# A change to a kernel

A Trainium2 kernel in raw Bass. Each change is traced through the code before it is run; then its result is given, and at the end why.

## The inputs

From the reference program:

~~~python
D_MODEL = 1024
BATCH = 1
SEQ = 512
DEPTH = 2
HEAD_DIM = 64
ROPE_THETA = 10000.0
NORM_EPS = 1e-6
BLOCK = 128
A_HEADS = 6
IDX_HEADS = 8
IDX_DIM = 64
TOPK_MAX = 256
B_GROUPS = ((128, 1), (512, 4), (2048, 16))
B_HEADS_PER_GROUP = 4
B_HEADS = B_HEADS_PER_GROUP * len(B_GROUPS)
C_HEADS = 8
C_KV_HEADS = 2
C_WINDOW = 128
N_BRANCHES = 3
D_FF = 4 * D_MODEL
IN_WIDTHS = (A_HEADS * HEAD_DIM, HEAD_DIM, HEAD_DIM,
             IDX_HEADS * IDX_DIM, IDX_DIM, IDX_HEADS,
             B_HEADS * HEAD_DIM, B_HEADS * HEAD_DIM, B_HEADS * HEAD_DIM,
             C_HEADS * HEAD_DIM, C_KV_HEADS * HEAD_DIM, C_KV_HEADS * HEAD_DIM,
             N_BRANCHES * D_MODEL)
IN_WIDTH = sum(IN_WIDTHS)
SB_HEADS = 4
MLA_HEADS = 4
RWKV_HEADS = 8
SB_WIDTH = SB_HEADS * HEAD_DIM
MLA_WIDTH = MLA_HEADS * HEAD_DIM
RWKV_WIDTH = RWKV_HEADS * HEAD_DIM
MIX_WIDTH = SB_WIDTH + MLA_WIDTH + RWKV_WIDTH
MLA_Q_LORA = 192
MLA_KV_LORA = 128
MLA_NOPE_DIM = 64
MLA_ROPE_DIM = 32
def setup_inputs(seed=0):
    out = dict(first_inputs(seed))
    for name, value in second_inputs(seed + 1).items():
        if name != "x":
            out[name + "_2"] = value
    return out
def setup_inputs(seed=0):
    import zlib
    import numpy as np
    out = dict(_drawn_inputs(seed))
    spreads = {}
    factors = {'idx_k_norm': 3.262,
     'sinks': 8.0,
     'mla_q_norm_2': 8.0,
     'mla_kv_norm_2': 8.0,
     'rwkv_w2_2': 3.809,
     'rwkv_a0_2': 6.695,
     'rwkv_gn_g_2': 8.0,
     'rwkv_gn_b_2': 8.0,
     'ffn_conv_b_2': 8.0}
    for name, (base, spread) in spreads.items():
        noise = np.random.default_rng([zlib.crc32(name.encode()), seed]).standard_normal(out[name].shape)
        drawn = base * np.exp(spread * noise) if base else spread * noise
        out[name] = __import__('jax').numpy.asarray(drawn.astype(out[name].dtype))
    for name, factor in factors.items():
        out[name] = (out[name] * factor).astype(out[name].dtype)
    return out
~~~

## The kernel

This version passes the check below. Parts that the changes do not touch are left out, as marked.

~~~python
from contextlib import ExitStack
import numpy as np
import concourse.bass as bass
from concourse import mybir
F32 = mybir.dt.float32
F32R = mybir.dt.float32r
I32 = mybir.dt.int32
ALU = mybir.AluOpType
ACT = mybir.ActivationFunctionType
AX_X = mybir.AxisListType.X
P = 128
L = 512
D = 1024
DC = D // P
TB = L // P
DEPTH = 2
# ... lines 17 to 29 left out
ROOM = 53208
# ... lines 31 to 41 left out
N_P1 = 33
C1_INV, C1_SIGN, C1_ID, C1_ONE, C1_BLK, C1_CAUSAL, C1_WIN, C1_DIL = 0, 1, 2, 130, 258, 386, 514, 770
C1_DIL16 = C1_DIL + 4 * L
N_C1 = C1_DIL16 + 2 * P
# ... lines 46 to 70 left out
    def up(self, instruction, by=1):
        instruction.then_inc(self.sem, by)
        self.n += by
        return self.sem, self.base + self.n
class Banks:
    def __init__(self, start=0, count=8):
        self.fills, self.at, self.next, self.count = [start] * 8, {}, 0, count
# ... lines 78 to 81 left out
        self.at[name] = (b, self.fills[b], 0)
    def plan_body(self, names, times):
        at = []
        before = list(self.fills)
# ... lines 86 to 94 left out
def build(nc, d, debug=False, stop=None):
    ctx = ExitStack()
    with ctx:
        sems = []
        def sem(name):
            x = ctx.enter_context(nc.semaphore(name))
            sems.append(x)
            return x
        def sb(name, shape, dt=F32):
            return ctx.enter_context(nc.sbuf_tensor(name, shape, dt))
        def place(name, at, *shape, dt=F32):
            n = int(np.prod(shape))
            assert at >= 0 and at + n <= ROOM
            return nc.alloc_sbuf_tensor_at(name, [P, *shape], dt, offset=BASE + 4 * at)
        h = place("h", 0, DC, L)
        cst = place("cst", 4096, 4800)
        prm = place("prm", 8896, 200)
        small = place("small", 9096, 64)
        ctx.enter_context(nc.sbuf_tensor("fence", [P, ROOM], F32))
        ps = ctx.enter_context(nc.psum_tensor("ps", [P, 8, L], F32))
        SHARED = ("rope_arg", "rope_sin", "squared", "root", "normed", "o_kept", "h_ready", "mixed", "w_hi", "w_lo",
                  "sq_used", "u_hi", "u_lo", "m_hi", "ahead", "ln_out", "spread", "turned", "part_hi", "part_lo", "next_hi",
                  "next_lo", "kept_prm", "u_lo_dve")
        EVEN = ("row_min", "exped", "den_ready", "scaled", "scaled_dve", "first_hi", "hidden_kept", "slab_used", "relu_kept", "hid_sq", "q_kept",
# ... lines 119 to 123 left out
        sets = []
        for turn, names in enumerate((SHARED + EVEN, SHARED + ODD)):
            sems = []
            own = [sem(f"{n}_{turn}") for n in ("act_own", "dve_own", "loaded")]
# ... lines 128 to 133 stand in the diff
            nums = [x.num for x in sems]
            assert sorted(nums) == list(range(min(nums), max(nums) + 1))
            sems, full, read, landed, S, act_own, dve_own, loaded = sets[1 if sems is sets[0][0] else 0]
            nc.gpsimd.sem_clear(range(min(nums), max(nums) + 1))
        ident = cst[:, C1_ID:C1_ID + P]
        ones = cst[:, C1_ONE:C1_ONE + P]
        blk = cst[:, C1_BLK:C1_BLK + P]
        causal = cst[:, C1_CAUSAL:C1_CAUSAL + P]
# ... lines 142 to 145 left out
        cos, sin = place("cos", 52184, L)[:, :], place("sin", 52696, L)[:, :]
# ... lines 147 to 154 left out
        def weight_room(tag, at, raws, width=2048, split_at=None):
            raw = place(f"raw_{tag}", at, raws, width)
            hi_at, lo_at = split_at or (at + raws * width, at + (raws + 2) * width)
            hi, lo = place(f"w_hi_{tag}", hi_at, 2, width, dt=F32R), place(f"w_lo_{tag}", lo_at, 2, width, dt=F32R)
# ... lines 159 to 163 left out
        def fetch_ahead(sy, raw, w, k, width):
            for j in range(2):
                sy.dma_start(raw[:, j, 0:width], w[bass.ds(layer, 1), k + j, :, 0:width].rearrange("a p c -> p (a c)"))\
                  .then_inc(S["ahead"], 16)
            sy.wait_ge(S["ahead"], 32)
# ... lines 169 to 172 left out
        def come_ahead(sy):
            for j in range(2):
                sy.sem_inc(landed[j], 16)
        def bank_to_fill(pe, jobs, name, it=None):
# ... lines 177 to 182 left out
        def bank_filled(eng, jobs, name, it=None):
            b, n, per = jobs.at[name]
            eng.wait_ge(full[b], it * per + n if per else n)
            return b
        def read_of(jobs, name, it=None):
# ... lines 188 to 210 left out
        def square_adds(pool, total, sq, count=DC - 1):
# ... lines 212 to 217 left out
        def token_root(act, jobs, name):
            act.wait_ge(*read_of(jobs, name))
            nc.scalar.activation(token_cols, token_cols, ACT.Sqrt).then_inc(S["root"], 1)
        def token_inverse(dve, jobs, name, own, roots=1, eps=1e-6):
            b = bank_filled(dve, jobs, name)
            nc.vector.tensor_scalar(token_cols, ps[:, b, 0:2 * TB:2], 1.0 / D, eps, ALU.mult, ALU.add).then_inc(read[b], 1)
            dve.wait_ge(S["root"], roots)
            dve.wait_ge(*own.up(nc.vector.reciprocal(token_cols, token_cols)))
            nc.vector.tensor_copy(flat[:, :, :], token_cols.unsqueeze(2).to_broadcast([P, TB, P])).then_inc(S["spread"], 1)
# ... lines 227 to 234 left out
        def apply_and_low(dve, gain):
            for c in range(DC):
                nc.vector.scalar_tensor_tensor(normed[:, c, :], h[:, c, :], prm[:, gain + c:gain + c + 1], RSTD, ALU.mult, ALU.mult)\
                  .then_inc(S["normed"], 1)
# ... lines 239 to 248 stand in the diff
        def wait_low(pe, c):
            pe.wait_ge(S["u_lo_dve" if c % 2 else "u_lo"], c // 2 + 1)
        def norm_root(act, jobs, name, r):
            act.wait_ge(*read_of(jobs, name))
            nc.scalar.activation(r, r, ACT.Sqrt).then_inc(S["root"], 1)
# ... lines 254 to 258 left out
        def norm_apply(dve, gain, r, x, dst=None, lo=False):
            for c in range(DC):
                if c >= 4 and dst is None:
                    dve.wait_ge(S["u_lo"], c - 3)
                nc.vector.scalar_tensor_tensor(x[:, c % 4, :] if dst is None else dst[:, c, :], h[:, c, :],
                                               prm[:, gain + c:gain + c + 1], r, ALU.mult, ALU.mult)\
# ... lines 265 to 269 left out
        def split_u_hi(act, x):
            for c in range(DC):
                act.wait_ge(S["normed"], c + 1)
                nc.scalar.activation(u_hi[:, c, :], x[:, c % 4, :], ACT.Copy).then_inc(S["u_hi"], 1)
        def lo_chunk(eng, x, c):
            eng.wait_ge(S["u_hi"], c + 1)
            eng.tensor_tensor(u_lo[:, c, :], x[:, c % 4, :], u_hi[:, c, :].bitcast(F32), ALU.subtract).then_inc(S["u_lo"], 1)
# ... lines 277 to 279 left out
        def split_w_hi(act, W, k, count, width=2048):
            raw, hi, lo = W
            nc.scalar.activation(hi[:, k % 2, 0:width], raw[:, k % raw.shape[1], 0:width], ACT.Copy).then_inc(S["w_hi"], 1)
        def split_w_lo(dve, W, k, count, width=2048):
            raw, hi, lo = W
            dve.wait_ge(S["w_hi"], count)
            nc.vector.tensor_tensor(lo[:, k % 2, 0:width], raw[:, k % raw.shape[1], 0:width],
                                    hi[:, k % 2, 0:width].bitcast(F32), ALU.subtract).then_inc(S["w_lo"], 1)
# ... lines 288 to 300 left out
        def dense_tile(pe, jobs, name, W, k, half, first_wait=None, it=None, x=None, first=0):
            b = bank_to_fill(pe, jobs, name, it)
            x_hi, x_lo = (u_hi, u_lo) if x is None else x
            w_hi, w_lo = (w[:, k % 2, 0:2048].rearrange("p (k c) -> p k c", c=256)[:, :, half * P:(half + 1) * P]
# ... lines 305 to 311 left out
        SLABS = (0, S1_V, S1_V + 3, 2, 3, 4, 12, 1, 5, 6, 7, 8, 9, 10, 11, S1_V + 1, S1_V + 2)
        SHARED_TILE = {T_IK: T_AK, T_CK: T_CK + 1}
        V_WIDTH = (2 * 256 - 56, 2 * 256)
        WA_raw, WA_lo = place("raw_a", 19912, 4, 2048), place("w_lo_a", 19912, 4, 2048, dt=F32R)
# ... lines 316 to 321 stand in the diff
            of = lambda k: d["w1"][layer:layer + 1, k, :, 0:2048].rearrange("a p (k c) -> p (a k) c", c=256)
            if k >= S1_V:
                first = i if i % 2 else i - 1
                to = WA_raw[:, i % 4, :].rearrange("p (k c) -> p k c", c=512)
                rows = slice((i - first) * DC // 2, (i - first + 1) * DC // 2)
                return [(to[:, :, 256 * e:256 * (e + 1)], of(SLABS[first + e])[:, rows, :]) for e in range(2)]
            shared = [(t, o) for t, o in SHARED_TILE.items() if t // 2 == k]
            if not shared:
                return [(to, of(k))]
            t, o = shared[0]
            a, b = t % 2 * P + HD, o % 2 * P
            at = [(slice(0, a), k, slice(0, a)), (slice(a, a + HD), o // 2, slice(b, b + HD)), (slice(a + HD, 256), k, slice(a + HD, 256))]
            return [(to[:, :, x], of(j)[:, :, y]) for x, j, y in at if x.start < x.stop]
        AHEAD_DMAS = 1 + sum(len(w1_pieces(0, i)) for i in range(AHEAD))
        def fetch_next(sy, layer):
            sy.dma_start(prm[:, 0:N_P1], d["prm1"][layer:layer + 1].rearrange("a p c -> p (a c)")).then_inc(S["ahead"], 16)
            for i in range(AHEAD):
                for to, of in w1_pieces(layer, i):
                    sy.dma_start(to, of).then_inc(S["ahead"], 16)
        def next_hi(act, i):
            act.wait_ge(S["ahead"], 16 * AHEAD_DMAS)
            nc.scalar.activation(WA_hi[:, i, :], WA_raw[:, i, :], ACT.Copy).then_inc(S["next_hi"], 1)
        def next_lo(dve, i):
            dve.wait_ge(S["next_hi"], i + 1)
            nc.vector.tensor_tensor(WA_lo[:, i, :], WA_raw[:, i, :], WA_hi[:, i, :].bitcast(F32), ALU.subtract)\
              .then_inc(S["next_lo"], 1)
# ... lines 348 to 352 left out
        def fetch_next2(sy, layer, room):
            sy.wait_ge(S["kept_prm"], 1)
            sy.dma_start(prm[:, 0:N_P2], d["prm2"][layer:layer + 1].rearrange("a p c -> p (a c)")).then_inc(S["ahead"], 16)
            sy.wait_ge(*room)
            for i in range(AHEAD):
                to = WP_raw[:, i, :].rearrange("p (k c) -> p k c", c=256)
                cols = lambda k, at, n: (d["w2"][layer:layer + 1, k, :, 0:2048]
                                         .rearrange("a p (k c) -> p (a k) c", c=256)[:, :, at:at + n])
                if SLABS2[i] == T2_CQ // 2:
                    sy.dma_start(to[:, :, 0:SWAP_TO], cols(T2_CQ // 2, 0, SWAP_TO)).then_inc(S["ahead"], 16)
                    sy.dma_start(to[:, :, SWAP_TO:256], cols(T2_KRS // 2, SWAP_AT, RD)).then_inc(S["ahead"], 16)
                else:
                    sy.dma_start(to, cols(SLABS2[i], 0, 256)).then_inc(S["ahead"], 16)
        def next_hi2(act, i):
            act.wait_ge(S["ahead"], 16 * (AHEAD + 2))
            nc.scalar.activation(WP_hi[:, i, :], WP_raw[:, i, :], ACT.Copy).then_inc(S["next_hi"], 1)
        def next_lo2(dve, i):
            dve.wait_ge(S["next_hi"], i + 1)
            nc.vector.tensor_tensor(WP_lo[:, i, :], WP_raw[:, i, :], WP_hi[:, i, :].bitcast(F32), ALU.subtract)\
              .then_inc(S["next_lo"], 1)
        def last_in(jobs, bank):
            return max((n, name) for name, (b, n, _) in jobs.at.items() if b == bank)[1]
        jobs = Banks()
        jobs.plan("sum")
        with nc.Block() as block:
            @block.sync
# ... lines 379 to 399 stand in the diff
                dve.wait_ge(landed[0], 32)
                inv2pi, magic = float(np.float32(1 / (2 * np.pi))), 12582912.0
                c1 = 6.28125
                c2 = float(np.float32(2 * np.pi - c1))
# ... lines 404 to 406 left out
                t = own.up(nc.vector.tensor_scalar(ikn, swp[:, 1, :], cst[:, C1_INV:C1_INV + 1], None, ALU.mult))
                dve.wait_ge(*t)
                for dst, quarter in ((sin, 0.0), (cos, 0.25)):
# ... lines 410 to 413 left out
                    t = own.up(nc.vector.tensor_scalar(iksq, iksq, magic, None, ALU.subtract))
# ... lines 415 to 418 left out
                    dve.wait_ge(*t)
                    t = own.up(nc.vector.scalar_tensor_tensor(dst, iksq, -c3, dst, ALU.mult, ALU.add))
                    dve.wait_ge(*t)
                    t = own.up(nc.vector.tensor_scalar(dst, dst, float(np.float32(quarter * 2 * np.pi)), 3.1415925,
# ... lines 423 to 446 stand in the diff
            of_slab = lambda k: [t for t in (2 * k, 2 * k + 1) if k < S1_V and t < N_QK and t not in SHARED_TILE.values()]
            TILES = [t for k in SLABS for t in of_slab(k)]
            INDEX = [(b, hp) for b in range(1, TB) for hp in range(IDX_HEADS // 2)]
            INDEX_AT = [4 + i for i in range(len(INDEX))]
# ... lines 451 to 454 left out
            def landings(i):
                return 16 * sum(1 if j < AHEAD else len(w1_pieces(0, j)) for j in range(i % 4, i + 1, 4))
            jobs = Banks(count=6)
            halves = ps[:, 6:8, :]
            for i, k in enumerate(SLABS):
# ... lines 460 to 464 left out
                for t in of_slab(k):
                    jobs.plan(("t", t))
                    n = TILES.index(t)
                    if n in INDEX_AT:
                        b, hp = INDEX[INDEX_AT.index(n)]
                        for e in range(2):
# ... lines 471 to 476 stand in the diff
                    pe.wait_ge(S["slab_lo"], i - FULL_LO + 1)
            def split_a_hi(act, jobs, i):
                if i < len(SLABS):
                    act.wait_ge(landed[i % 4], landings(i))
                    if i - 3 == VPAIR[0]:
                        act.wait_ge(S["v_half"], 1)
                    elif i >= 3:
# ... lines 484 to 489 stand in the diff
                   .then_inc(done, 1)
            with nc.Block() as block:
                @block.sync
                def _(sy, jobs=jobs):
                    come_ahead(sy)
                    for i, k in list(enumerate(SLABS))[AHEAD:]:
                        if i >= 4:
                            b, n, _ = jobs.at[last_of(i - 4)]
# ... lines 498 to 503 stand in the diff
                        bs = [bank_to_fill(pe, jobs, ("t", t)) for t in ts]
                        tiles = [(ps[:, b, :], *(w.rearrange("p (k c) -> p k c", c=256)[:, :, t % 2 * P:(t % 2 + 1) * P]
                                                 for w in (WA_hi[:, i % 3, :], WA_lo[:, i % 4, :]))) for b, t in zip(bs, ts)]
# ... lines 507 to 514 left out
                    def values(i, s):
                        for kh in range(2):
                            slab_ready(pe, i + kh)
                            w_hi, w_lo = (w.rearrange("p (k c) -> p k c", c=512)[:, :, 0:V_WIDTH[s]]
                                          for w in (WA_hi[:, (i + kh) % 3, :], WA_lo[:, (i + kh) % 4, :]))
                            for tb in range(TB):
                                b = bank_to_fill(pe, jobs, ("v", s, tb)) if kh == 0 else jobs.at["v", s, tb][0]
                                tok = slice(tb, L, TB) if s == 1 else slice(tb * P, (tb + 1) * P)
# ... lines 523 to 534 left out
                    def index(b, hp):
                        if b == 1:
                            pe.wait_ge(S["roped"], 1 + TILES.index(T_IQ + hp))
                        for e in range(2):
                            bank = bank_to_fill(pe, jobs, ("index", b, 2 * hp + e))
                            r = slice(HD * e, HD * e + HD)
# ... lines 541 to 551 left out
                                tile(i, t)
                            n = TILES.index(t)
                            if n in INDEX_AT:
                                index(*INDEX[INDEX_AT.index(n)])
# ... lines 556 to 562 stand in the diff
                        if i >= 2:
                            act.wait_ge(S["roped"], i - 1)
                        for q in range(4):
                            o = q ^ 1
                            nc.scalar.activation(halves[32 * q:32 * q + 32, i % 2, :], src[32 * o:32 * o + 32, :],
                                                 ACT.Copy).then_inc(S["swapped"], 1)
# ... lines 569 to 576 left out
                    for i, k in enumerate(SLABS):
                        if i in VPAIR:
# ... lines 579 to 584 left out
                            for tb in range(TB):
                                b = bank_filled(act, jobs, ("v", s, tb))
                                if s == 1:
                                    nc.scalar.activation(bv[:, tb, 256:768], ps[:, b, :], ACT.Copy).then_inc(read[b], 1)
                                else:
                                    at = 256
                                    nc.scalar.activation(bv[:, tb, 0:256], ps[:, b, 0:256], ACT.Copy)
                                    nc.scalar.activation(av[:, tb, :], ps[:, b, at:at + HD], ACT.Copy)
                                    nc.scalar.activation(cv[:, tb, :], ps[:, b, at + HD:at + 3 * HD], ACT.Copy)
                                    nc.scalar.activation(iw[:, tb, :], ps[:, b, at + 3 * HD:at + 3 * HD + IDX_HEADS], ACT.Copy,
# ... lines 595 to 608 left out
                                if n - 1 in INDEX_AT:
                                    index(*INDEX[INDEX_AT.index(n - 1)])
                            split_a_hi(act, jobs, i + 3)
                @block.gpsimd
# ... lines 613 to 624 stand in the diff
                    nc.vector.tensor_copy(ikn, ps[:, b, :]).then_inc(read[b], 1)
                    def rope(i, t, src, done):
                        dve.wait_ge(S["swapped"], 4 * (i + 1))
                        nc.vector.tensor_tensor(qk[:, t, :], src, cos, ALU.mult).then_inc(*done[:2])
                        dve.wait_ge(*own.up(nc.vector.tensor_tensor(halves[:, i % 2, :], halves[:, i % 2, :], sin, ALU.mult)))
                        dve.wait_ge(done[0], done[2])
                        if t in SHARED_TILE:
                            lower, upper = slice(0, HD), slice(HD, P)
                            for to, row, frm in ((SHARED_TILE[t], upper, upper), (SHARED_TILE[t], lower, upper), (t, upper, lower)):
                                dve.wait_ge(*own.up(nc.vector.tensor_tensor(qk[row, to, :], qk[frm, t, :], halves[frm, i % 2, :],
# ... lines 635 to 663 left out
                    def topk():
                        for b in range(1, TB):
                            row = score[:, b - 1, 0:(b + 1) * P]
                            for _ in range(TOPK // 8):
                                yield b
                                dve.wait_ge(*own.up(nc.vector.max(out=small[:, 32:40], in_=row)))
                                dve.wait_ge(*own.up(nc.vector.match_replace(out=row, in_to_replace=small[:, 32:40],
# ... lines 671 to 727 left out
            def half(hd):
# ... lines 729 to 736 left out
            def turn_done(eng, jobs, k):
                bank, n, _ = jobs.at["pt", k, len(turned(k)) - 1]
                eng.wait_ge(full[bank], n)
            with nc.Block() as block:
                @block.sync
                def _(sy, jobs=jobs):
                    last_b = max(k for k, unit in enumerate(units) if unit[0] == "B")
                    for e in range(2):
                        bank, n, _ = jobs.at["logits", last_b, 1, e]
                        sy.wait_ge(full[bank], n)
                    fetch_ahead(sy, WC[0], d["w1"], S1_MERGE, SLOT)
# ... lines 748 to 817 left out
                def pt_copy(eng, jobs, k, part):
                    bank = bank_filled(eng, jobs, ("pt", k, part))
                    if k >= 2:
                        b, m, _ = jobs.at["o", k - 2]
                        eng.wait_ge(full[b], m)
# ... lines 823 to 827 left out
                def _(act, jobs=jobs):
                    for s0, s1, s2, s3, s4 in steps():
# ... lines 830 to 838 left out
                        if s4 is not None:
# ... lines 840 to 842 left out
                            nc.scalar.activation(o_hi[:, tile, cols], ps[:, bank, 0:P], ACT.Copy).then_inc(S["o_kept"], 1)
                        if s2 == len(units) - 4:
                            act.wait_ge(S["ahead"], 32)
                            nc.scalar.activation(WC[1][:, 0, 0:FIRST], WC[0][:, 0, 0:FIRST], ACT.Copy).then_inc(S["first_hi"], 1)
                        if s2 is not None and not pt_by_dve(s2):
                            for part in range(len(turned(s2))):
                                bank, dst, src = pt_copy(act, jobs, s2, part)
                                nc.scalar.activation(dst, src, ACT.Copy).then_inc(read[bank], 1)
                @block.gpsimd
                def _(pool, jobs=jobs):
                    for k, unit in enumerate(units):
                        if k in BY_DVE:
                            continue
                        x, w = exps(k)
                        pool.wait_ge(S["den_ready"], k + 1)
                        before = [j for j in range(k) if units[j][0] == "B"]
                        if unit[0] == "B" and len(before) >= 2:
                            turn_done(pool, jobs, before[-2])
                        for e in range(2):
                            dst, src = (wide[:, wide_at(k), e, :], ident) if unit[0] == "B" else (x[:, e, 0:w], x[:, e, 0:w])
                            nc.gpsimd.tensor_scalar(dst, src, per_unit(INV_AT, k)[:, e:e + 1], None, ALU.mult)\
                              .then_inc(S["scaled"], 1)
                @block.vector
                def _(dve, jobs=jobs):
                    own = Signal(dve_own)
                    dve.wait_ge(*own.up(nc.vector.tensor_scalar(prm[:, P1_NSINK:P1_NSINK + C_HEADS],
                                                                prm[:, P1_SINK:P1_SINK + C_HEADS], -1.0, None, ALU.mult)))
                    for s0, s1, s2, s3, s4 in steps():
                        if s0 is not None:
# ... lines 872 to 898 left out
                            elif br == "C":
                                sink = slice(2 * j, 2 * j + 2)
                                dve.wait_ge(*own.up(nc.vector.tensor_tensor(mn, part0, prm[:, P1_NSINK:P1_NSINK + C_HEADS][:, sink],
# ... lines 902 to 906 left out
                        if s4 is not None:
# ... lines 908 to 911 left out
                            nc.vector.tensor_tensor(o_lo[:, tile, cols], ps[:, bank, 0:P], o_hi[:, tile, cols].bitcast(F32),
                                                    ALU.subtract).then_inc(read[bank], 1)
# ... lines 914 to 917 left out
                        if s1 is not None:
# ... lines 919 to 930 left out
                            if k == len(units) - 1:
                                dve.wait_ge(S["first_hi"], 1)
# ... lines 933 to 947 left out
            with nc.Block() as block:
                @block.sync
                def _(sy, jobs=jobs):
                    def fetch(k, j):
                        sy.dma_start(WC[0][:, j, :], d["w1"][bass.ds(layer, 1), bass.ds(k, 1)].rearrange("a b p c -> p (a b c)"))\
                          .then_inc(landed[j], 16)
                    banks_counted(sy)
                    come_ahead(sy)
                    with sy.Fori(1, N_C // 2) as it:
                        for j in range(2):
                            sy.wait_ge(S["w_lo"], it * 2 + (j - 1))
                            fetch(it * 2 + (S1_MERGE + j), j)
                    sy.wait_ge(S["w_lo"], N_C)
                    fetch_ahead(sy, WF[0], d["w1"], S1_UP, 2048)
# ... lines 962 to 995 left out
                def _(act, jobs=jobs):
                    act.wait_ge(landed[0], 16)
                    nc.scalar.activation(WC[1][:, 0, FIRST:SLOT], WC[0][:, 0, FIRST:SLOT], ACT.Copy).then_inc(S["w_hi"], 1)
                    act.wait_ge(landed[1], 16)
                    split_w_hi(act, WC, 1, 2, SLOT)
                    with act.Fori(0, DC // 2) as it:
                        for q in range(2):
                            act.wait_ge(S["gated"], it * 2 + (q + 1))
                            for j in range(3):
                                b = bank_filled(act, jobs, ("gate", q, j), it)
                                nc.scalar.activation(gate[:, j, :], ps[:, b, :], ACT.Sigmoid).then_inc(read[b], 1)
                                if j == 1:
                                    act.wait_ge(landed[0], it * 32 + 16 * (q + 2))
                                    split_w_hi(act, WC, 0, None, SLOT)
                            act.wait_ge(S["gated"], it * 2 + (q + 2))
                            nc.scalar.activation(m_hi[:, bass.ds(it * 2 + q, 1), :].rearrange("p a c -> p (a c)"), gtmp[:, 0, :],
                                                 ACT.Copy).then_inc(S["m_hi"], 1)
                            act.wait_ge(landed[1], it * 32 + 16 * (q + 2))
# ... lines 1014 to 1021 left out
                    for k in range(2, N_WO):
                        act.wait_ge(landed[k % 2], 16 * ((N_MERGE + k) // 2 + 1))
# ... lines 1024 to 1028 left out
                    act.wait_ge(S["ahead"], 16 * AHEAD)
# ... lines 1030 to 1034 left out
                def _(pool):
                    square_adds(pool, sq_sum, four)
                @block.vector
                def _(dve, jobs=jobs):
# ... lines 1039 to 1041 left out
                    nc.vector.tensor_tensor(WC[2][:, 0, FIRST:SLOT], WC[0][:, 0, FIRST:SLOT], WC[1][:, 0, FIRST:SLOT].bitcast(F32),
                                            ALU.subtract).then_inc(S["w_lo"], 1)
                    split_w_lo(dve, WC, 1, 2, SLOT)
                    with dve.Fori(0, DC // 2) as it:
                        for q in range(2):
# ... lines 1047 to 1057 left out
                            nc.vector.tensor_tensor(gtmp[:, 0, :], gtmp[:, 0, :], gtmp[:, 1, :], ALU.add).then_inc(dve_own, 1)
                            dve.wait_ge(*read_of(jobs, ("branch", q, 2), it))
                            dve.wait_ge(dve_own, it * 2 + (q + 1))
# ... lines 1061 to 1095 left out
            with nc.Block() as block:
                @block.sync
                def _(sy, jobs=jobs):
                    def fetch(k, j):
                        sy.dma_start(WF[0][:, j, :], d["w1"][bass.ds(layer, 1), bass.ds(k, 1), :, 0:2048]
                                     .rearrange("a b p c -> p (a b c)")).then_inc(landed[j], 16)
                    banks_counted(sy)
                    sy.sem_inc(S["slab_used"], 1)
                    come_ahead(sy)
                    with sy.Fori(1, NS) as it:
                        for j in range(2):
                            sy.wait_ge(S["w_lo"], it * 2 + (j - 1))
                            fetch(it * 2 + (S1_UP + j), j)
                    room = S["slab_used"], 1 + (HF // 2 - 1) + (5 if layer < DEPTH - 1 else 6)
                    if layer < DEPTH - 1:
                        sy.wait_ge(S["normed"], DC)
                        sy.wait_ge(*room)
                        fetch_next(sy, layer + 1)
                    else:
                        for c in (slice(0, C1_ID), slice(C2_CAUSAL, C2_SIN)):
                            sy.dma_start(cst[:, c], d["cst2"][:, c]).then_inc(loaded, 16)
                        for to, frm in ((slice(0, 96), slice(0, 96)), (slice(96, P), slice(64, 96))):
                            sy.dma_start(cst[to, C2_SIN:N_C2], d["cst2"][frm, C2_SIN:N_C2]).then_inc(loaded, 16)
                        fetch_next2(sy, 0, room)
# ... lines 1120 to 1131 left out
                            dense_tile(pe, jobs, ("up", t), WF, t // 2, t % 2, it=hf)
# ... lines 1133 to 1167 left out
                def slab_done(eng, jobs, k, hf):
                    if k == -2:
                        eng.wait_ge(S["slab_used"], hf * (HF // 2 - 1) + 1)
                    elif k == -1:
                        for b in range(8):
                            eng.wait_ge(full[b], hf * per_half[b] + before[b])
                    elif k < HF // 2:
                        b, n, per = jobs.at["up", 2 * k + 1]
                        eng.wait_ge(full[b], hf * per + n)
                    else:
                        eng.wait_ge(S["slab_used"], hf * (HF // 2 - 1) + (k - HF // 2 + 2))
                @block.scalar
                def _(act, jobs=jobs):
                    act.sem_inc(S["w_hi"], AHEAD)
                    for hf in range(2):
                        def split(k):
                            if AHEAD * (hf == 0) <= k < NS:
                                act.wait_ge(landed[k % 2], hf * (8 * NS) + 16 * (k // 2 + 1))
# ... lines 1186 to 1191 left out
                        for t in range(HF):
# ... lines 1193 to 1196 left out
                            nc.scalar.activation(hid_hi[:, row(t), :], hid[:, t % 2, :], ACT.Copy).then_inc(S["m_hi"], 1)
# ... lines 1198 to 1209 left out
                def _(pool):
                    pool.sem_inc(S["w_lo"], AHEAD)
                    for c in range(0, DC, 2):
                        low_part(pool, nc.gpsimd, c, S["u_lo"])
                    for hf in range(2):
                        for k in range(AHEAD * (hf == 0), NS):
                            pool.wait_ge(S["w_hi"], hf * NS + (k + 1))
                            nc.gpsimd.tensor_tensor(WF[2][:, k % 2, :], WF[0][:, k % 2, :], WF[1][:, k % 2, :].bitcast(F32),
                                                    ALU.subtract).then_inc(S["w_lo"], 1)
                    if layer == DEPTH - 1:
                        pool.wait_ge(S["w_lo"], 2 * NS)
                        pool.wait_ge(loaded, 64)
                        for c in (C2_RW, C2_RW + P, C2_ND, C2_NO, C2_NDT):
                            nc.gpsimd.tensor_copy(cst[HD:P, c:c + HD], cst[HD:P, c + HD:c + P])
                        i4 = cst[:, C2_I4:C2_I4 + 512].rearrange("p (k b c) -> p k b c", b=2, c=HD)
                        nc.gpsimd.tensor_copy(i4[0:HD, :, 1, :], i4[0:HD, :, 0, :])
                        nc.gpsimd.tensor_copy(i4[HD:P, :, 0, :], i4[HD:P, :, 1, :]).then_inc(S["k_ready"], 1)
                        pool.wait_ge(S["k_ready"], 1)
                    square_adds(pool, sq_sum, squares8, DC - 2)
# ... lines 1229 to 1279 left out
        before = place("before", 15304, PAIRS, L)[:, :, :]
# ... lines 1281 to 1288 left out
        def shifted_low(eng, ops, c, done):
            eng.wait_ge(S["ln_out"], c + 1)
            ops.tensor_tensor(u_lo[:, c, :], h[:, c, :], u_hi[:, c, :].bitcast(F32), ALU.subtract).then_inc(done, 1)
        for layer in range(DEPTH):
# ... lines 1293 to 1322 left out
            with nc.Block() as block:
                @block.sync
                def _(sy, jobs=jobs):
                    come_ahead(sy)
                    for i, k in list(enumerate((*SLABS, S2_V)))[AHEAD:]:
                        if i >= 3:
                            b, n, _ = jobs.at[last_tile(i - 3)]
                            sy.wait_ge(full[b], n)
                        sy.dma_start(WP_raw[:, i % 3, :],
                                     d["w2"][bass.ds(layer, 1), k, :, 0:2048].rearrange("a p c -> p (a c)"))\
                          .then_inc(landed[i % 3], 16)
                        if i == 2:
                            sy.dma_start(lora, d["w2"][bass.ds(layer, 1), S2_LORA, :, 0:1024].rearrange("a p c -> p (a c)"))\
                              .then_inc(S["lora_landed"], 16)
                        if i == 3:
                            mla = d["w2"][layer, S2_MLA]
                            for kt in range(2):
                                up = mla[:, 2 * MLA_HEADS * QW * kt:2 * MLA_HEADS * QW * (kt + 1)]\
                                    .rearrange("p (s h c) -> p s h c", s=2, c=QW)
                                sy.dma_start(uq[:, kt, :, 0:QW], up[:, 0]).then_inc(landed[3], 16)
                                sy.dma_start(uq[:, kt, :, QW:P], up[:, 1, :, NOPE:QW]).then_inc(landed[3], 16)
                            sy.dma_start(ukv, mla[:, 4 * MLA_HEADS * QW:4 * MLA_HEADS * QW + 512]).then_inc(landed[3], 16)
                    sy.wait_ge(landed[3], 5 * 16)
                @block.tensor
                def _(pe, jobs=jobs):
                    for n, t in enumerate(TILES):
# ... lines 1349 to 1369 left out
                        if n == SUM_AT[1]:
                            b = bank_to_fill(pe, jobs, "ckv_sum")
                            pe.wait_ge(S["mla_squared"], 3)
                            nc.tensor.matmul(ps[:, b, :], ones, msq[:, 2, :], start=True, stop=True).then_inc(full[b], 1)
# ... lines 1374 to 1399 left out
                def _(act, jobs=jobs):
                    def split(i):
                        if i <= len(SLABS):
                            act.wait_ge(landed[i % 3], 16 * (i // 3 + 1))
# ... lines 1404 to 1406 left out
                            nc.scalar.activation(WP_hi[:, i % 2, :], WP_raw[:, i % 3, :], ACT.Copy).then_inc(S["w_hi"], 1)
                    act.sem_inc(S["w_hi"], AHEAD)
                    for c in range(DC):
                        act.wait_ge(S["normed"], c + 1)
                        for dst, done in ((u_hi, "u_hi"), (h, "ln_out")):
                            nc.scalar.activation(dst[:, c, :], h[:, c, :], ACT.Identity,
                                                 bias=small[:, NORM_SHIFT + c:NORM_SHIFT + c + 1]).then_inc(S[done], 1)
                            act.wait_ge(S["u_hi"], c + 1)
                    act.wait_ge(S["prm_ready"], 1)
                    for n, t in enumerate(TILES):
                        b = bank_filled(act, jobs, ("t", t))
                        if t < T2_RW:
                            dst = [sbqk[:, 0, :], sbqk[:, 1, :], sbqk[:, 2, :], sbqk[:, 3, :], cq[:, 0, :], cq[:, 1, :],
                                   ckv][t]
                            nc.scalar.activation(dst, ps[:, b, :], ACT.Copy).then_inc(read[b], 1)
# ... lines 1422 to 1450 left out
                        if n in ROOT_AT:
                            i = ROOT_AT.index(n)
                            act.wait_ge(*read_of(jobs, ("cq_sum", "ckv_sum")[i]))
                            nc.scalar.activation(mrs[:, 2 * i, :], mrs[:, 2 * i, :], ACT.Sqrt).then_inc(S["root"], 1)
# ... lines 1455 to 1462 left out
                def _(pool):
                    for c in range(0, DC, 2):
                        shifted_low(pool, nc.gpsimd, c, S["u_lo"])
                    for i in [i for i in range(AHEAD, len(SLABS) + 1) if i != HALF + 1]:
                        pool.wait_ge(S["w_hi"], i + 1)
                        nc.gpsimd.tensor_tensor(WP_lo[:, i % 3, :], WP_raw[:, i % 3, :], WP_hi[:, i % 2, :].bitcast(F32),
                                                ALU.subtract).then_inc(S["slab_lo"], 1)
# ... lines 1470 to 2085 left out
                def _(sy, jobs=jobs):
                    b, n, _ = jobs.at["y", NCH - 3]
                    sy.wait_ge(full[b], n)
                    fetch_ahead(sy, W2[0], d["w2"], S2_WO, 2048)
# ... lines 2090 to 2153 left out
                def _(pool, jobs=jobs):
                    nc.gpsimd.memset(state[0], 0.0).then_inc(S["state_ready"], 1)
                    for g in range(-1, NR + 1):
                        for s in range(len(SOLVE)):
                            if s == 1 and g + 1 < NR:
                                pool.wait_ge(*read_of(jobs, ("ba", g + 1)))
                                nc.gpsimd.tensor_tensor(T("q1", g + 1), i4, T("ndt", g + 1), ALU.subtract).then_inc(S["nd_ready"], 1)
                            for step in FLOW.get((g, s), ()):
                                flow_pool(pool, jobs, *step)
                    for step in LAST:
                        flow_pool(pool, jobs, *step)
# ... lines 2165 to 2403 left out
                            dense_tile(pe, jobs, ("up", j), W2, j, 1, it=it)
# ... lines 2405 to 2408 left out
                        dense_tile(pe, jobs, ("up", f"t{j}"), W2, j, 1)
# ... lines 2410 to 2615 left out
            def _(dve):
                for c in range(DC):
                    apply_kept(c)
            @block.scalar
            def _(act):
                for c in range(DC):
                    act.wait_ge(S["normed"], c + 1)
                    nc.scalar.activation(h[:, c, :], h[:, c, :], ACT.Identity, bias=small[:, NORM_SHIFT + c:NORM_SHIFT + c + 1])\
                      .then_inc(S["ln_out"], 1)
            @block.sync
            def _(sy):
                for c in range(DC):
                    sy.wait_ge(S["ln_out"], c + 1)
                    sy.dma_start(d["out"][c], h[:, c, :]).then_inc(stored, 16)
                sy.wait_ge(stored, 16 * DC)
# ... lines 2631 to 2635 left out
def _padded(x, width=SLOT):
# ... lines 2637 to 2658 left out
    for half in range(2):
# ... lines 2660 to 2731 left out
def layout(x):
# ... lines 2733 to 2740 left out
    prm = np.zeros((DEPTH, P, N_P1), np.float32)
    for l in range(DEPTH):
        prm[l, :, P1_ATTN:P1_ATTN + 8] = _columns(f("attn_norm")[l])
        prm[l, :, P1_MLP:P1_MLP + 8] = _columns(f("mlp_norm")[l])
        prm[l, :, P1_IK] = np.tile(f("idx_k_norm")[l], 2)
# ... lines 2746 to 2752 left out
    prm = np.zeros((DEPTH, P, N_P2), np.float32)
    for l in range(DEPTH):
        for n, at in (("rwkv_mu", P2_MU), ("rwkv_w0", P2_W0), ("rwkv_a0", P2_A0), ("rwkv_k_k", P2_KK), ("rwkv_k_a", P2_KA),
                      ("rwkv_r_k", P2_RK), ("rwkv_gn_g", P2_GNG), ("rwkv_gn_b", P2_GNB), ("mla_kv_norm", P2_KVN),
                      ("ln1_g", P2_LN1G), ("ln1_b", P2_LN1B), ("ln2_g", P2_LN2G), ("ln2_b", P2_LN2B),
                      ("ffn_conv_w", P2_CW), ("ffn_conv_b", P2_CB)):
# ... lines 2759 to 2777 left out
~~~

## The check

Each version is built for the chip and then run in the instruction-level simulator with its race detector on. The run must end, and the outputs must be finite and agree with the reference within bounds. A version can fail by a data race, a semaphore race, a deadlock, NaN or inf, wrong values, a read of memory that it has not written, or a refusal by the build. The simulator fills memory that was never written with NaN and refuses most reads of bytes that still belong to an earlier tile.

## Change 1, to the kernel above

~~~diff
--- before.py
+++ after.py
@@ -128,6 +128,7 @@
             sets.append((sems, [sem(f"bank{b}_full_{turn}") for b in range(8)], [sem(f"bank{b}_read_{turn}") for b in range(8)],
                          [sem(f"raw{i}_landed_{turn}") for i in range(4)], {n: sem(f"{n}_{turn}") for n in names}, *own))
         stored = sem("stored")
+        second_slab, late_cst = (ctx.enter_context(nc.semaphore(n)) for n in ("second_slab", "late_cst"))
         sems, full, read, landed, S, act_own, dve_own, loaded = sets[0]
         def close_block():
             nonlocal sems, full, read, landed, S, act_own, dve_own, loaded
@@ -239,10 +240,12 @@
                 if c % 2 == 0 and c > 0:
                     low_part(dve, nc.vector, c - 1, S["u_lo_dve"])
             low_part(dve, nc.vector, DC - 1, S["u_lo_dve"])
-        def split_normed(act):
+        def split_normed(act, behind={}):
             for c in range(DC):
                 act.wait_ge(S["normed"], c + 1)
                 nc.scalar.activation(u_hi[:, c, :], normed[:, c, :], ACT.Copy).then_inc(S["u_hi"], 1)
+                if c in behind:
+                    behind[c]()
         def low_part(eng, ops, c, done):
             eng.wait_ge(S["u_hi"], c + 1)
             ops.tensor_tensor(u_lo[:, c, :], normed[:, c, :], u_hi[:, c, :].bitcast(F32), ALU.subtract).then_inc(done, 1)
@@ -316,6 +319,7 @@
         WA_hi = place("w_hi_a", 28104, 3, 2048, dt=F32R)
         AHEAD = 2
         squares8 = place("squares8", 13256, DC, L)
+        calm = place("calm", 9160, L)[:, :]
         def w1_pieces(layer, i):
             k = SLABS[i]
             to = WA_raw[:, i % 4, :].rearrange("p (k c) -> p k c", c=256)
@@ -379,21 +383,37 @@
             def _(sy):
                 sy.dma_start(swp[:, 0, :].bitcast(I32), d["pos"]).then_inc(landed[0], 16)
                 sy.dma_start(cst[:, 0:C1_ID], d["cst1"][:, 0:C1_ID]).then_inc(landed[0], 16)
+                sy.dma_start(cst[:, C1_ID:C1_CAUSAL], d["cst1"][:, C1_ID:C1_CAUSAL]).then_inc(landed[1], 16)
                 for c in range(DC):
-                    sy.dma_start(h[:, c, :], d["x"][c]).then_inc(loaded, 16)
-                sy.dma_start(cst[:, C1_ID:C1_CAUSAL], d["cst1"][:, C1_ID:C1_CAUSAL]).then_inc(landed[1], 16)
-                fetch_next(sy, 0)
-                sy.dma_start(cst[:, C1_CAUSAL:N_C1], d["cst1"][:, C1_CAUSAL:N_C1]).then_inc(landed[2], 16)
-                sy.wait_ge(landed[2], 16)
+                    sy.dma_start(h[:, c, :], d["x"][c]).then_inc(loaded if c < DC // 2 else landed[2], 16)
+                sy.dma_start(prm[:, 0:N_P1], d["prm1"][0:1].rearrange("a p c -> p (a c)")).then_inc(S["ahead"], 16)
+                for to, of in w1_pieces(0, 0):
+                    sy.dma_start(to, of).then_inc(landed[3], 16)
+                for to, of in w1_pieces(0, 1):
+                    sy.dma_start(to, of).then_inc(second_slab, 16)
+                sy.dma_start(cst[:, C1_CAUSAL:N_C1], d["cst1"][:, C1_CAUSAL:N_C1]).then_inc(late_cst, 16)
+                sy.wait_ge(S["ahead"], 16)
+            def rows_of_first(half):
+                return slice(1024 * half, 1024 * (half + 1))
             @block.tensor
             def _(pe, jobs=jobs):
+                def idle_products(count, width):
+                    for _ in range(count):
+                        nc.tensor.matmul(ps[:, 6, 0:width], calm[:, 0:P], calm[:, 0:width], start=True, stop=True)
                 b = bank_to_fill(pe, jobs, "sum")
+                pe.wait_ge(S["part_lo"], 1)
+                idle_products(4, L)
                 pe.wait_ge(landed[1], 16)
                 for c in range(DC):
                     pe.wait_ge(S["squared"], c + 1)
                     m = token_sum(pe, b, c, squares8[:, c, :])
                 m.then_inc(full[b], 1)
+                idle_products(5, L // 2)
                 token_turn(pe)
+                idle_products(3, L // 2)
+            @block.gpsimd
+            def _(pool):
+                nc.gpsimd.memset(calm, 0.0).then_inc(S["part_lo"], 1)
             @block.vector
             def _(dve, jobs=jobs):
                 own = Signal(dve_own)
@@ -423,24 +443,37 @@
                                                        ALU.add, ALU.min))
                     dve.wait_ge(*t)
                     nc.vector.tensor_scalar(dst, dst, -3.1415925, None, ALU.max).then_inc(S["rope_arg"], 1)
-                for i in range(AHEAD):
-                    next_lo(dve, i)
+                def first_lo(half):
+                    at = rows_of_first(half)
+                    dve.wait_ge(S["next_hi"], half + 1)
+                    nc.vector.tensor_tensor(WA_lo[:, 0, at], WA_raw[:, 0, at], WA_hi[:, 0, at].bitcast(F32), ALU.subtract)\
+                      .then_inc(S["next_lo"], 1)
+                dve.wait_ge(S["rope_sin"], 2)
+                own.up(nc.vector.tensor_scalar(sin, sin, cst[:, C1_SIGN:C1_SIGN + 1], None, ALU.mult))
+                first_lo(0)
                 token_inverse(dve, jobs, "sum", own)
-                dve.wait_ge(S["rope_sin"], 2)
-                nc.vector.tensor_scalar(sin, sin, cst[:, C1_SIGN:C1_SIGN + 1], None, ALU.mult).then_inc(dve_own, 1)
+                first_lo(1)
             @block.scalar
             def _(act, jobs=jobs):
                 def wave(n, dst):
                     act.wait_ge(S["rope_arg"], n + 1)
                     nc.scalar.activation(dst, dst, ACT.Sin).then_inc(S["rope_sin"], 1)
-                wave(0, sin)
-                act.wait_ge(loaded, 16 * DC)
+                def first_hi(half):
+                    at = rows_of_first(half)
+                    nc.scalar.activation(WA_hi[:, 0, at], WA_raw[:, 0, at], ACT.Copy).then_inc(S["next_hi"], 1)
                 for c in range(DC):
+                    if c == DC // 2:
+                        wave(0, sin)
+                    if c % (DC // 2) == 0:
+                        act.wait_ge(loaded if c == 0 else landed[2], 16 * DC // 2)
                     nc.scalar.activation(squares8[:, c, :], h[:, c, :], ACT.Square).then_inc(S["squared"], 1)
                 wave(1, cos)
-                for i in range(AHEAD):
-                    next_hi(act, i)
+                act.wait_ge(landed[1], 16)
+                nc.scalar.activation(small[:, 40:41], ones[:, 0:1], ACT.Sqrt)
+                act.wait_ge(landed[3], 16 * len(w1_pieces(0, 0)))
+                first_hi(0)
                 token_root(act, jobs, "sum")
+                first_hi(1)
         close_block()
         for layer in range(DEPTH):
             VPAIR = [i for i, k in enumerate(SLABS) if k >= S1_V][0::2]
@@ -471,6 +504,8 @@
                             jobs.plan(("index", b, 2 * hp + e))
             rel = four[:, 2:4, :]
             def slab_ready(pe, i):
+                if layer == 0 and i == 1:
+                    pe.wait_ge(S["part_lo"], 2)
                 if AHEAD <= i < FULL_LO:
                     pe.wait_ge(S["w_lo"], i - AHEAD + 1)
                 elif i >= FULL_LO:
@@ -484,6 +519,15 @@
                         b, n, _ = jobs.at[last_of(i - 3)]
                         act.wait_ge(full[b], n)
                     nc.scalar.activation(WA_hi[:, i % 3, :], WA_raw[:, i % 4, :], ACT.Copy).then_inc(S["w_hi"], 1)
+            def second_hi(act, half):
+                at = slice(1024 * half, 1024 * (half + 1))
+                act.wait_ge(second_slab, 16 * len(w1_pieces(0, 1)))
+                nc.scalar.activation(WA_hi[:, 1, at], WA_raw[:, 1, at], ACT.Copy).then_inc(S["part_hi"], 1)
+            def second_lo(eng, half):
+                at = slice(1024 * half, 1024 * (half + 1))
+                eng.wait_ge(S["part_hi"], half + 1)
+                eng.tensor_tensor(WA_lo[:, 1, at], WA_raw[:, 1, at], WA_hi[:, 1, at].bitcast(F32), ALU.subtract)\
+                   .then_inc(S["part_lo"], 1)
             def split_a_lo(eng, i, done):
                 eng.wait_ge(S["w_hi"], i + 1)
                 eng.tensor_tensor(WA_lo[:, i % 4, :], WA_raw[:, i % 4, :], WA_hi[:, i % 3, :].bitcast(F32), ALU.subtract)\
@@ -498,6 +542,8 @@
                             sy.wait_ge(full[b], n)
                         for to, of in w1_pieces(layer, i):
                             sy.dma_start(to, of).then_inc(landed[i % 4], 16)
+                    if layer == 0:
+                        sy.wait_ge(late_cst, 16)
                 @block.tensor
                 def _(pe, jobs=jobs):
                     def tile(i, *ts):
@@ -556,7 +602,7 @@
                 @block.scalar
                 def _(act, jobs=jobs):
                     act.sem_inc(S["w_hi"], AHEAD)
-                    split_normed(act)
+                    split_normed(act, {3: lambda: second_hi(act, 0), 5: lambda: second_hi(act, 1)} if layer == 0 else {})
                     for i in range(AHEAD, FULL_LO):
                         split_a_hi(act, jobs, i)
                     def swap(i, src):
@@ -613,12 +659,17 @@
                 def _(pool):
                     for c in range(0, DC, 2):
                         low_part(pool, nc.gpsimd, c, S["u_lo"])
+                    if layer == 0:
+                        second_lo(nc.gpsimd, 0)
                     for i in range(FULL_LO, len(SLABS)):
                         split_a_lo(nc.gpsimd, i, S["slab_lo"])
                 @block.vector
                 def _(dve, jobs=jobs):
                     own = Signal(dve_own)
                     apply_and_low(dve, P1_ATTN)
+                    if layer == 0:
+                        second_lo(nc.vector, 1)
+                        dve.wait_ge(late_cst, 16)
                     for i in range(AHEAD, FULL_LO):
                         split_a_lo(nc.vector, i, S["w_lo"])
                     b = bank_filled(dve, jobs, ("t", 0))
~~~

### Trace

1. Hunks in order.
 - Two semaphores, `second_slab` and `late_cst`, are made with `nc.semaphore` directly.
 - `split_normed` gains callbacks that run after chosen chunks.
 - `calm` is placed at words 9160 to 9672.
 - In the first block, sync reorders its DMAs over `landed[0..3]`, `loaded`, `S["ahead"]` and the two new semaphores. PE gains products into PSUM bank 6. Pool gains a memset of `calm`. DVE and ACT split slab 0 in halves.
 - `slab_ready` gains a wait on `part_lo`. `second_hi` and `second_lo` are new.
 - In the second block of layer 0, sync and DVE wait on `late_cst`. ACT, Pool and DVE split slab 1.

2. Do the new semaphores disturb the clearing? `sem(...)` appends to the current `sems` list, but the new ones bypass it. `close_block` asserts contiguous numbers over the lists and clears only that range, so neither new semaphore is cleared. `second_slab` and `late_cst` each get one batch of increments and keep their value across the close.

3. DMA counts in the first block.
 - `landed[0]`: `pos` and the first cst piece give 32, and DVE waits 32.
 - `landed[1]`: one DMA gives 16. PE and ACT wait for it.
 - `loaded`: chunks 0 to 3 give 64. `landed[2]`: chunks 4 to 7 give 64. ACT waits `16 * DC // 2` = 64 on `loaded` at c=0 and on `landed[2]` at c=4.
 - `ahead`: only prm, 16, and sync waits 16.
 - `landed[3]`: the pieces of slab 0, and ACT waits exactly `16 * len(w1_pieces(0, 0))`.
 Every semaphore that the close clears has therefore reached its full count before the block ends, and no wait sits at a partial sum. The Trainium skill's DMA page asks for the full increment, which each wait has.

4. Does any engine cycle exist in the first block? DVE computes the argument for sin, then cos, incrementing `rope_arg` to 2; the printed lines there wait only on its own counter and `landed[0]`. ACT squares c=0..3, runs `wave(0, sin)` (rope_arg 1), squares 4..7, and runs `wave(1, cos)` (rope_arg 2). It then waits `landed[1]`, writes `small[:, 40:41]`, waits `landed[3]`, and runs `first_hi(0)`, giving next_hi 1. DVE waits rope_sin 2, scales sin, and takes next_hi 1 for `first_lo(0)`. `token_inverse` then waits for the sum bank, which needs squared 8, already issued by ACT. It increments `read[b]`, ACT's `token_root` follows with root 1, and `first_hi(1)` gives next_hi 2 for `first_lo(1)`. PE waits for part_lo 1 from Pool's memset, which depends on nothing. The chain is acyclic.

5. Is the in-place split of slab 0 safe? `WA_raw` and `WA_lo` share address 19912. The half 0:1024 is read by ACT before next_hi 1, and DVE overwrites it after that. The half 1024:2048 likewise uses next_hi 2. `sin` is scaled through `own.up` without a wait of its own, but the reciprocal's later `own` value includes it and is waited for. That count is from one engine, in order.

6. Could the dummy Sqrt race? It reads `ones`, guarded by `landed[1]`, and writes column 40 of `small`. The place of `token_cols` is left out, so suppose it were column 40. DVE first writes `token_cols` inside `token_inverse`, after `first_lo(0)` has waited for next_hi 1. ACT raises next_hi after the Sqrt, in its FIFO, so even an overlap is ordered. `topk` uses 32:40 and so stops short of it.

7. `calm` bytes. `small` ends at 9160 and `squares8` starts at 13256, so `calm` is clear of both, and of prm and WA. The 4096 words between them have the size of one DC by L buffer, perhaps `normed`; its line is left out. The places of `swp`, `ikn`, `iksq` and `flat` are left out too, so an overlap with those cannot be judged. The memset writes all 512 columns before `S["part_lo"]` becomes 1, and PE waits for that before reading. The operands are fp32 in SBUF, and the width of 512 fills exactly one bank, which is legal.

8. Bank 6. `jobs.plan("sum")` on a fresh `Banks()` should take a low bank; the body is partly left out. The idle products use `start=True`, write only, and nothing printed reads bank 6 in this block. `token_turn` writes its result, `RSTD`, at a place that is left out. If that were bank 6, the three trailing products would zero the norm factor. The next block keeps banks 6 and 7 out of its plan (`Banks(count=6)`), so `RSTD` is in one of those. No printed line decides it. The next printed writer of bank 6 is ACT's `swap`, after projection tiles from a later PE instruction. The PSUM rules confine `first_mm` clearing to the bank written, so the sum group in its own bank is not disturbed.

9. Block boundary: the last products carry no increment and read `calm`, which the next block may overwrite. Earlier code leaves work to the block's end too; how the block drains is not printed. The close is the boundary on which `prm` also relies.

10. Second block, layer 0. S is now the other set, so part_lo starts at 0 despite Pool's earlier increment. ACT runs c=0..3, then `second_hi(0)` after `second_slab` 32 (slab 1 is a V slab with two pieces), then c=4 and 5, `second_hi(1)`, c=6 and 7. part_hi reaches 1, then 2. Pool, after low parts 0, 2, 4, 6, takes part_hi 1. DVE, after `apply_and_low`, takes part_hi 2. Neither is needed by ACT's waits on `normed`, so ACT cannot be held by them. part_lo reaches 2 only when both halves are done, so two incrementing engines cannot satisfy PE's wait early.

11. Does PE touch slab 1 without the wait? `values` calls `slab_ready(pe, i + kh)` with i=1, which waits part_lo 2. Slot reuse: `WA_hi` slot 1 is rewritten at i=4 behind `v_half`; raw slot 1 at i=5 behind the full count of `last_of(1)`. Both follow those products. Slab 0 was finished in the first block. `landings` still counts 16 for j < AHEAD, matching `come_ahead`. Layer 1 still has `fetch_next` and leaves all layer-0 branches out.

12. Late masks: columns from C1_CAUSAL on. `ident`, `ones` and `blk` end at 386, before it, so they are covered by `landed[1]`. DVE waits `late_cst` before its `split_a_lo`, and sync waits it before the block closes, covering later blocks. Whether ACT or PE reads `causal` in this block is in left-out lines; the score work visible is on DVE.

13. Weighing: all printed counts, orders and in-place splits close. The riskiest new access is slab 1's unfinished DMA crossing the block, closed by `act.wait_ge(second_slab, 16 * len(w1_pieces(0, 1)))` and `pe.wait_ge(S["part_lo"], 2)`. The remaining doubt is the hidden home of `RSTD` against bank 6, and `calm` against hidden scratch. The forecast is a pass.

Verdict before the run: it passes the check (chance of passing: 80 in 100).

### Result

The version passed the check. It also gave the right result on a Trainium2 chip.

## Why change 1 passed

A near version failed with a data race:

~~~text
RaceCondition: Single-core race (core 0)
READ(small_52) without proper synchronization with prior op WRITE(small_52) which is DVE instruction #22, but this READ is only synchronized with DVE instructions through #21.
Prior Instruction I-221 : DVE Reciprocal wait:S[root_0]>=1 out=[dt.float32@small_52_set+44:[[64, 128], [1, 4]]] in=[dt.float32@small_52_set+44:[[64, 128], [1, 4]]]  update:S[dve_own_0]++1
Current Instruction I-223 : DVE TensorCopy wait:S[dve_own_0]>=17 out=[dt.float32@flat_81_set:[[512, 128], [1, 512]]] in=[dt.float32@small_52_set+44:[[64, 128], [1, 4], [0, 128]]]  update:S[spread_0]++1
~~~

From that version to this one:

~~~diff
--- before.py
+++ after.py
@@ -450,5 +450,5 @@
                       .then_inc(S["next_lo"], 1)
                 dve.wait_ge(S["rope_sin"], 2)
-                nc.vector.tensor_scalar(sin, sin, cst[:, C1_SIGN:C1_SIGN + 1], None, ALU.mult).then_inc(dve_own, 1)
+                own.up(nc.vector.tensor_scalar(sin, sin, cst[:, C1_SIGN:C1_SIGN + 1], None, ALU.mult))
                 first_lo(0)
                 token_inverse(dve, jobs, "sum", own)
~~~

The place most easily broken is `token_inverse`. Its `dve.wait_ge(*own.up(nc.vector.reciprocal(token_cols, token_cols)))` must not open before the Reciprocal completes, because the next copy reads `token_cols`. The change moves the scaling of `sin` ahead of this call. `own.up(...)` on that scaling raises both the hardware semaphore and the Python count, so the Reciprocal's target includes it.

In the near version the same scaling used a bare `.then_inc(dve_own, 1)`. The semaphore rose but `own.n` did not. I-223 therefore waits for 17, a value already reached once the scaling has incremented; the Reciprocal, I-221, makes 18. The message says exactly this: the read of `small_52` at +44 is synchronized only through DVE #21, while the write is #22. Before the change the bare increment stood after `token_inverse`, the last in that block, so no printed later wait was computed from the short count.

The deciding rule comes from the code's `up` and the message: a wait target must count every earlier increment. The Trainium skill's Vector engine page adds that the DRAIN does not make a same-engine read-after-write safe. Slab 1, whose DMA crosses the block, is held by `second_slab` on ACT and `part_lo` 2 on PE.

The trace in hindsight. The forecast was right. Step 5 decided it: "the reciprocal's later `own` value includes it". That is the counting which the near version lacked, though the step gave it only a sentence, and step 13 named slab 1 as the riskiest access instead. The message puts `token_cols` at elements 44 to 47 of `small`, so the Sqrt's column 40, left as a supposition in step 6, does not touch them. Steps 7 and 8 rested on left-out lines for `calm` against hidden scratch and `RSTD` against bank 6; the passing run and the right result on the chip show no damage there. Step 9's drain at the block's end was a guess, and the left-out reads of `causal` in step 12 stay unprinted.

To carry over. When an instruction that increments a counted semaphore is moved ahead of a wait built from a Python-side count, check that its increment goes through the same counter; a bare `.then_inc` that does not raise the count makes later targets one too low.
